# A change to a kernel

A Trainium2 kernel in Tile for eight cores. Each change is traced through the code before it is run; then its result is given, and at the end why.

## The inputs

From the reference program:

~~~python
D_MODEL = 1024
BATCH = 1
SEQ = 2048
DEPTH = 1
M_HEADS = 4
M_QK_DIM = 128
M_V_DIM = 256
M_QK_WIDTH = M_HEADS * M_QK_DIM
M_WIDTH = M_HEADS * M_V_DIM
G_HEADS = 8
G_QK_DIM = 128
G_V_DIM = 128
G_WIDTH = G_HEADS * G_V_DIM
CONV_WIDTH = 4
MIX_WIDTH = M_WIDTH + G_WIDTH
CHUNK = 64
EPS = 1e-6
IN_SPLITS = (M_QK_WIDTH, M_QK_WIDTH, M_WIDTH, M_WIDTH, M_WIDTH, M_HEADS, M_HEADS,
             3 * G_WIDTH, G_WIDTH, G_HEADS, G_HEADS)
IN_COLS = sum(IN_SPLITS)
kernel_name = "hymba_style_mlstm_gdn_hybrid"
_drawn_inputs = setup_float32
def setup_float32(seed: int = 0) -> dict:
    key = jax.random.key(0)
    ks = jax.random.split(key, 13)
    f32 = jnp.float32
    x = jax.random.normal(ks[0], (BATCH, SEQ, D_MODEL), f32)
    attn_norm = 1.0 + 0.02 * jax.random.normal(ks[1], (DEPTH, D_MODEL), f32)
    w_in = jax.random.normal(ks[2], (DEPTH, D_MODEL, IN_COLS), f32) * (D_MODEL ** -0.5)
    m_i_bias = 0.1 * jax.random.normal(ks[3], (DEPTH, M_HEADS), f32)
    m_f_bias = (jnp.linspace(3.0, 6.0, M_HEADS, dtype=f32)[None, :]
                + 0.1 * jax.random.normal(ks[4], (DEPTH, M_HEADS), f32))
    m_out_norm = 1.0 + 0.02 * jax.random.normal(ks[5], (DEPTH, M_WIDTH), f32)
    g_conv = jax.random.normal(ks[6], (DEPTH, CONV_WIDTH, 3 * G_WIDTH), f32) * (CONV_WIDTH ** -0.5)
    g_a_log = jnp.log(jax.random.uniform(ks[7], (DEPTH, G_HEADS), f32, 1.0, 16.0))
    dt = jnp.exp(jax.random.uniform(ks[8], (DEPTH, G_HEADS), f32, np.log(1e-3), np.log(1e-1)))
    g_dt_bias = dt + jnp.log(-jnp.expm1(-dt))
    g_out_norm = 1.0 + 0.02 * jax.random.normal(ks[9], (DEPTH, G_V_DIM), f32)
    w_out = jax.random.normal(ks[10], (DEPTH, MIX_WIDTH, D_MODEL), f32) * (MIX_WIDTH ** -0.5)
    final_norm = 1.0 + 0.02 * jax.random.normal(ks[11], (D_MODEL,), f32)
    return {"x": x, "attn_norm": attn_norm, "w_in": w_in, "m_i_bias": m_i_bias,
            "m_f_bias": m_f_bias, "m_out_norm": m_out_norm, "g_conv": g_conv,
            "g_a_log": g_a_log, "g_dt_bias": g_dt_bias, "g_out_norm": g_out_norm,
            "w_out": w_out, "final_norm": final_norm}
def setup_float32(seed=0):
    import zlib
    import numpy as np
    out = dict(_drawn_inputs(seed))
    spreads = {}
    factors = {'attn_norm': 3.353,
     'm_i_bias': 200.0,
     'm_out_norm': 135.992,
     'g_out_norm': 79.476,
     'final_norm': 22.525}
    for name, (base, spread) in spreads.items():
        noise = np.random.default_rng([zlib.crc32(name.encode()), seed]).standard_normal(out[name].shape)
        drawn = base * np.exp(spread * noise) if base else spread * noise
        out[name] = __import__('jax').numpy.asarray(drawn.astype(out[name].dtype))
    for name, factor in factors.items():
        out[name] = (out[name] * factor).astype(out[name].dtype)
    return out
def setup_inputs():
    return {k: jnp.asarray(v).astype(jnp.bfloat16) for k, v in setup_float32(0).items()}
~~~

## The kernel

This version passes the check below. Parts that the changes do not touch are left out, as marked.

~~~python
import math
from contextlib import ExitStack
import concourse.bass as bass
from concourse import mybir
from concourse.libnrt import PhysicalAddress, logical_to_physical_core_id
from concourse.replica_groups import get_dma_mask_from_physical
F32 = mybir.dt.float32
BF = mybir.dt.bfloat16
I32 = mybir.dt.int32
I16 = mybir.dt.int16
AF = mybir.ActivationFunctionType
OP = mybir.AluOpType
EPS = 1e-6
ALL = [list(range(8))]
LNC = -0.5 * math.log(128.0)
NEG = -1.0e9
def input_shard_spec():
    return {}
def kernel(tc, ins, outs):
    nc = tc.nc
    out = outs[0]
    ctx = ExitStack()
    V, A, G, T, SP = nc.vector, nc.scalar, nc.gpsimd, nc.tensor, nc.sync
    pid = nc.partition_id()
    h = pid // 2
    half = pid % 2
    with ExitStack() as ctx:
        cp = ctx.enter_context(tc.tile_pool(name="const", bufs=1))
        pp = ctx.enter_context(tc.tile_pool(name="psum", bufs=2, space=bass.MemoryType.PSUM))
        def C(shape, dt, name):
            return cp.tile(shape, dt, name=name)
        wp = ctx.enter_context(tc.tile_pool(name="work", bufs=2, reuse_waits="tile"))
        gctx = ExitStack()
        gp = gctx.enter_context(tc.tile_pool(name="grp", bufs=2, reuse_waits="tile"))
        wo = [C([128, 8, 1024], BF, f"wo{i}") for i in range(2)]
        def PS(shape, tag, dt=F32):
            return pp.tile(shape, dt, name=tag, tag=tag, bufs=dict(pp=3, sv=1, ek=2, rec=2)[tag])
        x = ins["x"][0]
        xv = x.rearrange("(j2 q r s) d -> q r j2 s d", j2=2, q=2, r=8)
        xs = [C([128, 1024], BF, f"xs{i}") for i in range(2)]
        nhalf = C([128, 4], F32, "nhalf")
        V.memset(nhalf[:], -0.5)
        dummy = C([128, 1], F32, "dummy")
        A.activation(dummy[:], nhalf[:, 0:1], AF.Square)
        gb = wo[1][:, 0, :]
        def load_x(eng, i, j2):
            eng.dma_start(out=xs[i][j2 * 64 : j2 * 64 + 64, :],
                          in_=xv[i, bass.ds(pid, 1), j2].rearrange("o s d -> (o s) d"))
        load_x(SP, 0, 0)
        load_x(A, 0, 1)
        SP.dma_start(out=gb, in_=ins["attn_norm"][0].partition_broadcast(128))
        load_x(A, 1, 1)
        load_x(SP, 1, 0)
        win = ins["w_in"][0].rearrange("(k p) c -> p k c", p=128)
        wgt = C([128, 8, 24], BF, "wgt")
        bia = C([128, 24], BF, "bia")
        V.memset(bia[:], 0.0)
        wG = C([128, 8, 512], BF, "wG")
        def load_wg(i):
            base = (5128, 4104, 6152, 7176)[i]
            return SP.dma_start(out=wG[:, :, i * 128 : (i + 1) * 128],
                                in_=win[:, :, bass.ds(pid * 128 + base, 128)])
        load_wg(0)
        SP.dma_start(out=wgt[:, :, 0:8], in_=win[:, :, 4096:4104])
        SP.dma_start(out=wgt[:, :, 8:24], in_=win[:, :, 8200:8216])
        gno = C([128, 1], BF, "gno")
        mno = C([128, 2], BF, "mno")
# ... lines 68 to 70 left out
        for b in range(3):
            SP.dma_start(out=cwT[:, b, :], in_=cwv[bass.ds(pid * 128, 128), b, :])
        SP.dma_start(out=alog[:], in_=ins["g_a_log"][0].partition_broadcast(128))
        SP.dma_start(out=bia[:, 16:24], in_=ins["g_dt_bias"][0].partition_broadcast(128))
        SP.dma_start(out=bia[:, 0:4], in_=ins["m_i_bias"][0].partition_broadcast(128))
        SP.dma_start(out=bia[:, 4:8], in_=ins["m_f_bias"][0].partition_broadcast(128))
        def early_loads():
            return [load_wg(1), load_wg(2)]
        wM = C([128, 8, 1024], BF, "wM")
        wov = ins["w_out"][0].rearrange("(k p) c -> p k c", p=128)
        def behind(trigger, loads):
            for ld in loads:
                tc.add_manual_dep(
                    ld.ins, trigger.ins.name,
                    mybir.DependencyInfo(mybir.DependencyClass.Sync, mybir.DependencyReason.DATA),
                    reason="weights needed later leave the DMA queues to the gather of x",
                )
        def later(ins, earlier):
            tc.add_manual_dep(
                ins.ins, earlier.ins.name,
                mybir.DependencyInfo(mybir.DependencyClass.NoSync, mybir.DependencyReason.SCHED_ONLY),
                reason="keep the queue of this engine free for more urgent work",
            )
        def late_loads():
            loads = [load_wg(3)]
            loads.append(SP.dma_start(out=gno[:], in_=ins["g_out_norm"].rearrange("o d -> d o")))
            loads.append(SP.dma_start(out=mno[:], in_=ins["m_out_norm"][0, bass.ds(h * 256, 256)].rearrange("(c p) -> p c", p=128)))
            for i, base in ((1, 512), (0, 0)):
                loads.append(SP.dma_start(out=wM[:, :, i * 128 : (i + 1) * 128],
                                          in_=win[:, :, bass.ds(h * 128 + base, 128)]))
            for i, base in enumerate((1024, 2048, 3072)):
                loads.append(SP.dma_start(out=wM[:, :, 256 + i * 256 : 512 + i * 256],
                                          in_=win[:, :, bass.ds(h * 256 + base, 256)]))
            for i in range(4):
                loads.append(SP.dma_start(out=wo[i // 2][:, (i % 2) * 4 : (i % 2) * 4 + 4, :],
                                          in_=wov[:, i * 4 : (i + 1) * 4, :]))
            return loads
        identb = C([128, 128], BF, "identb")
        G.memset(identb[:], 0.0)
        G.affine_select(out=identb[:], in_=identb[:], compare_op=OP.not_equal, fill=1.0, base=0,
                        pattern=[[-1, 128]], channel_multiplier=1)
        srcT = [wo[1][:, 4 + i, :].rearrange("p (k j s) -> p k j s", j=2, k=8) for i in range(2)]
        xnT = C([128, 4, 8, 8, 64], BF, "xnT")
        identf = C([128, 128], F32, "identf")
        V.tensor_copy(identf[:], identb[:])
# ... lines 116 to 120 left out
        par = C([128, 8], F32, "par")
        ji = C([128, 32], I32, "ji")
        hf = C([128, 1], F32, "hf")
        rm = C([128, 2], F32, "rm")
        G.iota(ji[:, 0:8], pattern=[[0, 4], [1, 2]], base=0, channel_multiplier=0)
        G.memset(rm[:], 0.0)
        G.affine_select(out=rm[:], in_=rm[:], compare_op=OP.is_ge, fill=1.0, base=63,
                        pattern=[[0, 2]], channel_multiplier=-1)
        V.tensor_copy(par[:], ji[:, 0:8])
        V.tensor_copy(hf[:], par[:, bass.ds(pid, 1)])
        V.tensor_tensor(rm[:, 0:1], rm[:, 0:1], hf[:], op=OP.is_equal)
# ... lines 132 to 140 left out
        SEL = C([128, 16, 128], BF, "SEL")
        pi = C([128, 32], I32, "pi")
        pf = C([128, 32], F32, "pf")
        jf = C([128, 32], F32, "jf")
# ... lines 145 to 158 left out
        diag = C([128, 3, 4, 128], BF, "diag")
        cwf = C([128, 3, 4], F32, "cwf")
        Npd = C([128, 8, 128], BF, "Npd")
        Td = C([128, 8, 128], BF, "Td")
        Zf = C([128, 8, 128], BF, "Zf")
# ... lines 164 to 192 left out
        def own_gates(i):
            V.tensor_copy(srcT[i][:, :, 1], tps[i][:, :, 1, :])
            for k in range(8):
                T.matmul(gog[:, i, :], lhsT=srcT[i][:, k].rearrange("p j s -> p (j s)"), rhs=wgt[:, k, :],
                         start=(i == 0 and k == 0), stop=(i == 1 and k == 7), skip_group_check=True)
        ssxs, xn_ = [], []
        warm = PS([128, 512], "pp")
        def warm_up():
            T.matmul(warm[:], lhsT=identb[:], rhs=xn_[0][:, 0:512], start=True, stop=True)
# ... lines 202 to 235 left out
        for j2 in range(2):
# ... lines 237 to 241 left out
        for c, (lo, w) in enumerate(((0, 0), (8, 0), (4, 1), (16, 0))):
# ... lines 243 to 248 left out
        with tc.collective(replica_groups=ALL, shared_outs=[xnT[:], grcv], sems=6, stream="x") as cc:
# ... lines 250 to 263 left out
            for i, snd in enumerate(sends):
                cc.wait_inc(cc.sems[i], incs[i], acquire=[grcv if snd is None else snd[0]])
        for t_ in (Npd, Td, Zf):
            last_setup = G.memset(t_[:], 0.0)
# ... lines 268 to 273 left out
        hpe = T.partition_id() % 2
        def xm(jj, k, lo, n):
            return xnF[:, bass.ds(hpe * 2 + jj, 1), k, lo : lo + n].rearrange("p o f -> p (o f)")
        coef = C([128, 2], F32, "coef")
# ... lines 278 to 296 left out
        Q = C([128, 5, 16], F32, "Q")
# ... lines 298 to 302 left out
        QH = C([128, 5, 8], F32, "QH")
# ... lines 304 to 314 left out
        RFB = C([128, 2, 128], BF, "RFB")
        RFm = C([128, 128], BF, "RFm")
        RFm2 = RFm[:].unsqueeze(1).to_broadcast([128, 2, 128])
        egq = C([128, 16], F32, "egq")
        def split3(src, i, n):
            V.tensor_copy(S3[:, i, 0:n], src)
            V.tensor_tensor(X32[:, 0:n], src, S3[:, i, 0:n], op=OP.subtract)
            V.tensor_copy(S3[:, i, 32 : 32 + n], X32[:, 0:n])
            V.tensor_tensor(S3[:, i, 64 : 64 + n], X32[:, 0:n], S3[:, i, 32 : 32 + n], op=OP.subtract)
            rps = PS([128, 128], "ek", BF)
            T.transpose(rps[:], S3[:, i, :], identb[:])
            return rps
        logs = []
        def gate_math():
            yield 0, 6000
            gr2 = grcv.rearrange("p (a b) f -> p b a f", b=2)
            V.tensor_tensor(gr2[:, 0], gr2[:, 0], gr2[:, 1], op=OP.add)
            gr3 = gr2[:, 0].rearrange("p a (j c) -> p a j c", c=4)
            pre4 = pre[:].rearrange("p c (j a) -> p c a j", a=4)
            for c in range(4):
                V.tensor_scalar(pre4[:, c], gr3[:, :, :, c], b4[:, c : c + 1], None, op0=OP.add)
            V.scalar_tensor_tensor(ab[:], z2, -1.0, z2, op0=OP.mult, op1=OP.max)
            later(A.activation(ab[:], ab[:], AF.Exp, scale=-1.0), tanh_ins[0])
            A.activation(ab[:], ab[:], AF.Ln, bias=1.0)
            V.scalar_tensor_tensor(ab[:], z2, 0.0, ab[:], op0=OP.max, op1=OP.add)
            logs.append(V.tensor_tensor(L2[:], ab[:], coef[:].unsqueeze(2).to_broadcast([128, 2, 16]), op=OP.mult))
            later(A.activation(beta[:], pre[:, 1, :], AF.Tanh, scale=0.5), tanh_ins[0])
            yield 0, 4000
            cps = PS([128, 2, 32], "ek")
# ... lines 344 to 349 left out
            V.tensor_scalar(RFB[:, 0, :], rps[:], -1.0, None, op0=OP.mult)
            V.tensor_scalar(beta[:], beta[:], 1.0, 0.5, op0=OP.add, op1=OP.mult)
            V.tensor_scalar(nga[:], gcol, -1.0, LNC, op0=OP.mult, op1=OP.add)
            A.activation(eg2[:], cs[:, :, 16:32], AF.Exp)
            V.tensor_tensor(kex[:], gl, gcol, op=OP.subtract)
# ... lines 355 to 357 left out
        def stab_math():
            V.tensor_tensor_scan(inc[:], one16[:], cs[:, 1, 0:16], 0.0, op0=OP.mult, op1=OP.add)
            V.tensor_tensor(Q[:, 2, :], inc[:], cs[:, 1, 0:16], op=OP.subtract)
            V.tensor_tensor(Q[:, 2, :], Q[:, 2, :], cs[:, 0, 0:16], op=OP.add)
            V.tensor_tensor(Q[:, 0, :], pre[:, 0, :], Q[:, 2, :], op=OP.subtract)
            yield 0, 1200
# ... lines 364 to 379 left out
            A.activation(wsd[:], wsd[:], AF.Exp)
            V.tensor_scalar(emt[:], Mh, -1.0, None, op0=OP.mult)
            yield 100, 2500
            rps = split3(emt[:], 1, 8)
            A.copy(RFm[:], rps[:])
            A.activation(fin[:], Mph, AF.Exp, scale=-1.0, bias=QH[:, 3, 0:1])
            V.tensor_tensor(emt[:], emt[:], Bh, op=OP.subtract)
            V.tensor_scalar(emt[:], emt[:], 41.0, None, op0=OP.min)
            A.activation(emt[:], emt[:], AF.Exp, scale=2.0, bias=lneps[:])
            V.tensor_scalar(ub[:], uh, LNC, None, op0=OP.add)
            V.tensor_scalar(mpb[:], Mph, LNC, None, op0=OP.add)
            yield 100, 0
        def tri_consts():
            later(V.tensor_scalar(pi[:], pi[:], 31, None, op0=OP.bitwise_and), logs[0])
            V.tensor_copy(pf[:], pi[:])
            V.tensor_copy(jf[:], ji[:])
            V.tensor_tensor(low[:], pf[:], jf[:], op=OP.is_gt)
            V.tensor_tensor(up[:], pf[:], jf[:], op=OP.is_lt)
            V.tensor_tensor(Ic[:], pf[:], jf[:], op=OP.is_equal)
            V.tensor_tensor(pi[:], pi[:], ji[:], op=OP.bitwise_xor)
            V.tensor_copy(pf[:], pi[:])
            for l in range(6):
                V.tensor_scalar(ge[:, l, :], pf[:], float(2**l), None, op0=OP.is_ge)
            V.tensor_tensor(ge[:, 0:5, :], ge[:, 0:5, :], ge[:, 1:6, :], op=OP.subtract)
            V.tensor_tensor(m0[:], ge[:, 0, :], low[:], op=OP.mult)
            for l in range(1, 5):
                V.tensor_tensor(mU[:, l, :], ge[:, l, :], up[:], op=OP.mult)
            yield 0, 0
        cb = [C([128, 516], BF, f"cb{b}") for b in range(3)]
        S32 = [C([128, 128], F32, f"S32_{i}") for i in range(2)]
        Sb = [C([128, 128], BF, f"Sb_{i}") for i in range(2)]
# ... lines 411 to 415 left out
        def gdn_kqv(g):
            kqT = gp.tile([128, 4, 2, 128], BF, name="kqT", bufs=4)
            vT = gp.tile([128, 4, 128], BF, name="vT", bufs=4)
            sqs = []
            def proj(b):
                ps = PS([128, 512], "pp")
                for k in range(8):
                    T.matmul(ps[:], lhsT=wG[:, k, b * 128 : (b + 1) * 128],
                             rhs=xnF[:, g, k, :], start=(k == 0), stop=(k == 7))
                    if k == 3:
                        yield 1050, 0
                if g == 0:
                    V.memset(cb[b][:, 0:3], 0.0)
                else:
                    V.tensor_copy(cb[b][:, 0:3], cb[b][:, 512:515])
                A.copy(cb[b][:, 3:515], ps[:])
                yield 1050, 0
            def conv(b):
                p2 = PS([128, 512], "pp")
                for t in range(4):
                    T.matmul(p2[:], lhsT=diag[:, b, t, :], rhs=cb[b][:, t : t + 512],
                             start=(t == 0), stop=(t == 3))
                th = wp.tile([128, 512], BF, name="th")
                tanh_ins.append(A.activation(th[:], p2[:], AF.Tanh, scale=0.5))
                dst = kqT[:, :, b, :] if b < 2 else vT[:]
                st[g]["silu"] = V.scalar_tensor_tensor(dst, th[:].rearrange("p (c f) -> p c f", c=4), 1.0,
                                       p2[:].rearrange("p (c f) -> p c f", c=4), op0=OP.add, op1=OP.mult)
                if b < 2:
                    sq = wp.tile([128, 4, 128], BF, name="sq", tag="sq", bufs=2)
                    G.tensor_tensor(sq[:], kqT[:, :, b, :], kqT[:, :, b, :], op=OP.mult)
                    sqs.append(sq)
            def norm2(b, ssq):
                for c in range(4):
                    T.matmul(ssq[:, c : c + 1], lhsT=sqs[b][:, c, :], rhs=onec[:], start=True, stop=True)
            yield from proj(0)
            yield from proj(1)
            conv(0)
            yield 1050, 0
            yield from proj(2)
            conv(1)
            yield 1050, 0
            conv(2)
            ssq = PS([128, 4], "rec")
            norm2(0, ssq)
            rk = gp.tile([128, 4], F32, name="rk", bufs=4)
            V.tensor_scalar(rk[:], ssq[:], 4 * EPS, None, op0=OP.add)
            G.tensor_tensor(rk[:], rk[:], nhalf[:], op=OP.pow)
            yield 1050, 0
            st[g].update(kqT=kqT, vT=vT, rk=rk, norm=norm2)
        def gdn_norm(g):
            yield 0, 2000
            ssq = PS([128, 4], "rec")
            st[g]["norm"](1, ssq)
            eq = gp.tile([128, 4], F32, name="eq", bufs=4)
            V.tensor_scalar(eq[:], ssq[:], 4 * EPS, EPS, op0=OP.add, op1=OP.mult)
            st[g].update(eq=eq)
            yield 100, 0
        def gdn_z(g):
            zt = gp.tile([128, 4, 128], BF, name="zt", bufs=4)
            zp = PS([128, 4, 128], "pp")
            for c in range(4):
                for k in range(8):
                    T.matmul(zp[:, c, :], lhsT=xnF[:, g, k, c * 128 : (c + 1) * 128],
                             rhs=wG[:, k, 384:512], start=(c == 0 and k == 0), stop=(c == 3 and k == 7),
                             skip_group_check=True)
                yield 540, 0
            th = wp.tile([128, 4, 128], BF, name="thz", tag="th")
            A.activation(th[:], zp[:], AF.Tanh, scale=0.5)
            V.scalar_tensor_tensor(zt[:], th[:], 1.0, zp[:], op0=OP.add, op1=OP.mult)
            st[g]["zt"] = zt
            yield 0, 0
        sup = [{} for _ in range(2)]
        def blocks(t, b):
            return t[32 * b : 32 * b + 32, :, 32 * b : 32 * b + 32]
        def bc8(m):
            return m.unsqueeze(1).to_broadcast([m.shape[0], 8, 32])
        def gdn_pre(g):
            kqT, vT, rk = st[g]["kqT"], st[g]["vT"], st[g]["rk"]
            u = sup[g // 2]
            if g % 2 == 0:
                u["Np"] = gp.tile([128, 8, 128], BF, name="Np", bufs=2)
            Np = u["Np"]
            o = 4 * (g % 2)
            sc = gp.tile([128, 4, 4], F32, name="sc", bufs=4)
            sc0 = V.tensor_tensor(sc[:, 0, :], beta[:, g * 4 : g * 4 + 4], rk[:], op=OP.mult)
            later(sc0, st[g]["silu"])
            V.tensor_scalar(sc[:, 1, :], sc[:, 0, :], 0.5, None, op0=OP.mult)
            V.scalar_tensor_tensor(sc[:, 2, :], sc[:, 0, :], -1.0, rk[:], op0=OP.mult, op1=OP.mult)
            V.tensor_tensor(sc[:, 3, :], sc[:, 2, :], eg[:, g * 4 : g * 4 + 4], op=OP.mult)
            AT = gp.tile([128, 4, 128], BF, name="AT", bufs=4)
            for c in range(4):
                cc = g * 4 + c
                E = PS([128, 512], "ek")
# ... lines 509 to 513 left out
                EN = wp.tile([128, 128], BF, name="EN")
                EA = wp.tile([128, 128], BF, name="EA")
# ... lines 516 to 522 left out
        def gdn_rows(g):
            kqT, vT, sc, u, o = st[g]["kqT"], st[g]["vT"], st[g]["sc"], sup[g // 2], 4 * (g % 2)
            if g % 2 == 0:
                u["kan"] = gp.tile([128, 8, 128], BF, name="kan", bufs=1)
# ... lines 527 to 530 left out
            EW = wp.tile([128, 4, 128], BF, name="EW", tag="th")
# ... lines 532 to 537 left out
            ke = gp.tile([128, 4, 128], BF, name="ke", bufs=4)
            vb = gp.tile([128, 4, 128], BF, name="vb", bufs=4)
            def bc(a):
                return a.unsqueeze(2).to_broadcast([128, 4, 128])
# ... lines 542 to 546 left out
        def gdn_solve(s_):
            u = sup[s_]
            Np = u["Np"]
            Ra = u["Ra"] = gp.tile([128, 8, 128], BF, name="Ra")
# ... lines 551 to 554 left out
            Tc = gp.tile([128, 8, 32], BF, name="Tc", bufs=1)
            Rc = gp.tile([128, 8, 32], BF, name="Rc", bufs=1)
            Zc = gp.tile([128, 8, 32], BF, name="Zc", bufs=1)
# ... lines 558 to 561 left out
            V.tensor_tensor(Tc[:], Tc[:], bc8(Ic[:]), op=OP.add)
            def expand(dst, src):
                for b in range(4):
                    (G if b % 2 else V).tensor_copy(blocks(dst, b), src[32 * b : 32 * b + 32])
# ... lines 566 to 604 left out
            Z6 = gp.tile([128, 8, 64], BF, name="Z6", bufs=1)
# ... lines 606 to 615 left out
            for i in range(2):
# ... lines 617 to 620 left out
                WTn = gp.tile([128, 4, 128], BF, name="WTn", bufs=3)
# ... lines 622 to 624 left out
        def gdn_rec(g):
            t = st[g]
            y = gp.tile([128, 4, 128], BF, name="y", bufs=1)
            for c in range(4):
# ... lines 629 to 633 left out
                vnb = wp.tile([128, 128], BF, name="vnb")
# ... lines 635 to 643 left out
                ss = wp.tile([128, 1], F32, name="ss")
                jk = wp.tile([128, 128], BF, name="jk", bufs=1)
                A.activation(jk[:], o[:], AF.Square, scale=1.0 / math.sqrt(128.0), accum_out=ss[:])
                t1 = wp.tile([128, 1], F32, name="t1")
# ... lines 648 to 655 left out
            yT = gp.tile([128, 4, 128], BF, name="yT", bufs=1)
            V.tensor_scalar(yT[:], yp[:], gsc[:], None, op0=OP.mult)
            dst = dG[:, g % 2, :, g // 2, :]
            with tc.collective(replica_groups=ALL, shared_outs=[dst], sems=1, stream="g") as cc_:
# ... lines 660 to 662 left out
                )
                cc_.wait_inc(cc_.sems[0], inc_, acquire=[dst])
            yield 260, 0
        mqk = C([128, 2, 1024], BF, "mqk")
# ... lines 667 to 677 left out
        def m_state():
            for c in range(8):
# ... lines 680 to 685 left out
                qk = wp.tile([128, 256], BF, name="qk")
# ... lines 687 to 696 left out
                T.matmul(kv[:], lhsT=ksr[:, c, :], rhs=v1[:, c, 0:257], start=True, stop=True)
                later(G.tensor_copy(Cb[:, c, :], C32[c % 2][:]), last_setup)
                V.scalar_tensor_tensor(C32[(c + 1) % 2][:], C32[c % 2][:], dcy[:, c : c + 1], kv[:],
                                       op0=OP.mult, op1=OP.add)
                yield 270, 0
            V.tensor_copy(csend[:], C32[0][:])
            with tc.collective(replica_groups=ALL, shared_outs=[cex], sems=1, stream="m") as cc_:
                inc_ = cc_.remote_dma_broadcast_einops(cex, csend[:], remote_sem=cc_.sems[0],
                                                       repeat="R p f -> S p R f")
                cc_.wait_inc(cc_.sems[0], inc_, acquire=[cex])
            yield 0, 0
        def cfix(c):
            return V.scalar_tensor_tensor(Cb[:, c, :], cin[:], fin[:, c : c + 1], Cb[:, c, :], op0=OP.mult, op1=OP.add)
        def m_cin():
            yield 0, 4000
            V.tensor_scalar(cin[:], cex[:, bass.ds(h * 2, 1), :].rearrange("p o f -> p (o f)"), hf[:], None,
                            op0=OP.mult)
            cfix(0)
            cfix(1)
            yield 0, 800
        gates_ = {}
        def m_gate(c):
# ... lines 719 to 721 left out
            E = PS([128, 384], "ek")
# ... lines 723 to 726 left out
            EP = wp.tile([128, 128], BF, name="EP")
            W = wp.tile([128, 128], BF, name="W")
# ... lines 729 to 734 left out
            for k in range(8):
                T.matmul(oz[:], lhsT=xm(jj, k, m * 128, 128),
                         rhs=wM[:, k, 512:1024], start=(k == 0), stop=(k == 7))
                if k == 3:
                    yield 1050, 0
            th = wp.tile([128, 512], BF, name="thm", tag="th")
            A.activation(th[:], oz[:], AF.Tanh, scale=0.5)
            zt = wp.tile([128, 256], BF, name="ztm")
            V.scalar_tensor_tensor(zt[:], th[:, 256:512], 1.0, oz[:, 256:512], op0=OP.add, op1=OP.mult)
            gate = wp.tile([128, 256], BF, name="gate", bufs=8)
            V.scalar_tensor_tensor(gate[:], th[:, 0:256], 1.0, zt[:], op0=OP.add, op1=OP.mult)
            gates_[c] = gate
            yield 1050, 0
        def m_fin(c):
# ... lines 749 to 753 left out
            qT, P, gate = mqk[:, 0, c * 128 : (c + 1) * 128], mqk[:, 1, c * 128 : (c + 1) * 128], gates_[c]
            num = PS([128, 257], "rec" if t_r[3].done else "ek")
            T.matmul(num[:], lhsT=P, rhs=v1[:, c, 0:257], start=True, stop=False)
            T.matmul(num[:], lhsT=qT, rhs=Cb[:, c, :], start=False, stop=True)
            ss = wp.tile([128, 1], F32, name="ssm")
            jk = wp.tile([128, 256], BF, name="jkm", bufs=1)
            A.activation(jk[:], num[:, 0:256], AF.Square, scale=1.0 / 16.0, accum_out=ss[:])
            d = wp.tile([128, 2], F32, name="dm")
            A.activation(d[:, 0:1], num[:, 256:257], AF.Square, scale=math.sqrt(EPS))
            G.tensor_scalar(ss[:], d[:, 0:1], emt[:, c : c + 1], ss[:], op0=OP.max, op1=OP.add)
            G.tensor_tensor(ss[:], ss[:], nhalf[:, 0:1], op=OP.pow)
            ym = wp.tile([128, 256], BF, name="ym")
            V.scalar_tensor_tensor(ym[:], num[:, 0:256], ss[:], gate[:], op0=OP.mult, op1=OP.mult)
            yield 260, 2600
            yp = PS([128, 2, 128], "sv", BF)
            for b in range(2):
                T.transpose(yp[:, b, :], ym[:, b * 128 : (b + 1) * 128], identb[:])
            for b in range(2):
                A.activation(yTm[jj][:, b, m * 128 : (m + 1) * 128], yp[:, b, :], AF.Copy, scale=msc[:, b : b + 1])
            yield 130, 0
        def m_send(p):
            dst = dM[:, p]
            with tc.collective(replica_groups=ALL, shared_outs=[dst], sems=1, stream="m") as cc_:
                inc_ = cc_.remote_dma_broadcast_einops(
                    dst, yTm[p][:, :, :], remote_sem=cc_.sems[0],
                    rearrange="R p c (S f) -> S p c R f",
                )
                cc_.wait_inc(cc_.sems[0], inc_, acquire=[dst])
            yield 0, 0
        outv = out[0].rearrange("(j r s) d -> j s r d", j=4, r=8)
        zzs, zfs, obs, fnb = [], [], [], []
        flat = "p a f -> p (a f)"
        spots = [wG[:].rearrange(flat)[:, r * 1024 : (r + 1) * 1024] for r in range(4)]
        spots += [Td[:].rearrange(flat), Npd[:].rearrange(flat), Zf[:].rearrange(flat),
                  diag[:].rearrange("p b t f -> p (b t f)")[:, 0:1024]]
        land = [spots, [wM[:, r, :] for r in range(8)]]
        whole = [[wG[:], Td[:], Npd[:], Zf[:], diag[:]], [wM[:]]]
        def late_pool():
            gctx.close()
            lp = ctx.enter_context(tc.tile_pool(name="late", bufs=1, reuse_waits="tile"))
            fnb.append(lp.tile([128, 1024], BF, name="fnb"))
            SP.dma_start(out=fnb[0][:], in_=ins["final_norm"][:].partition_broadcast(128))
            for p in range(2):
                zzs.append(lp.tile([128, 1024], F32, name=f"zz{p}"))
                zfs.append(lp.tile([128, 1024], F32, name=f"zf{p}"))
                obs.append(lp.tile([128, 1024], BF, name=f"ob{p}"))
            return
            yield
        acc = {}
        last_mm = [None]
        segs = ((0, 448), (448, 896), (896, 1024))
        def out_g(p):
            acc[p] = [PS([128, hi - lo], ("rec", "rec", "ek")[i] if p else "pp") for i, (lo, hi) in enumerate(segs)]
            for n, (lo, hi) in enumerate(segs):
                for r in range(8):
                    mm = T.matmul(acc[p][n][:], lhsT=dG[:, p, r].rearrange("p j s -> p (j s)"),
                             rhs=wo[1][:, r, lo:hi], start=(r == 0), stop=False)
                    if p == 1:
                        later(mm, last_mm[0])
                yield (hi - lo) * 4, 0
        def out_proj(p):
            zz, ob, zf = zzs[p], obs[p], zfs[p]
            ss = wp.tile([128, 3], F32, name="sso")
            rs = wp.tile([128, 1], F32, name="rso")
            for i, (lo, hi) in enumerate(segs):
                cols = slice(lo, hi)
                ps = acc[p][i][:]
                for k in range(8):
                    hh, c = divmod(k, 2)
                    mm = T.matmul(ps, lhsT=dM[:, p, c, 2 * hh : 2 * hh + 2].rearrange("p r s -> p (r s)"),
                             rhs=wo[0][:, k, cols], start=False, stop=(k == 7))
                last_mm[0] = mm
                V.tensor_tensor(zz[:, cols], ps, xs[p][:, cols], op=OP.add)
                A.activation(ob[:, cols], zz[:, cols], AF.Square, scale=1.0 / 32.0, accum_out=ss[:, i : i + 1])
                if i == 1:
                    G.tensor_scalar(rs[:], ss[:, 0:1], ss[:, 1:2], EPS, op0=OP.add, op1=OP.add)
                if i != 1:
                    gain = slice(0 if i == 0 else segs[1][0], hi)
                    V.tensor_tensor(zf[:, gain], zz[:, gain], fnb[0][:, gain], op=OP.mult)
                yield (hi - lo) * 4, 0
            G.tensor_tensor(rs[:], rs[:], ss[:, 2:3], op=OP.add)
            G.tensor_tensor(rs[:], rs[:], nhalf[:, 0:1], op=OP.pow)
            V.tensor_scalar(ob[:, 0:640], zf[:, 0:640], rs[:], None, op0=OP.mult)
            A.activation(ob[:, 640:1024], zf[:, 640:1024], AF.Copy, scale=rs[:])
            to_rank0(p, ob)
            halves = [(slice(j2 * 64, (j2 + 1) * 64), outv[p + 2 * j2]) for j2 in range(2)]
            for rows, dst in halves:
                SP.dma_start(out=dst[:, 0, :], in_=ob[rows])
            for rows, dst in halves:
                if p == 1:
                    SP.dma_start(out=dst[:, 1:8, :], in_=wM[rows, 1:8, :])
                    continue
                SP.dma_start(out=dst[:, 1:4, :],
                             in_=wG[rows].rearrange("p a f -> p (a f)")[:, 1024:4096].rearrange("p (r d) -> p r d", r=3))
                for r in range(4, 8):
                    SP.dma_start(out=dst[:, r, :], in_=spots[r][rows])
            yield 0, 0
        def to_rank0(p, ob):
            with tc.collective(replica_groups=ALL, shared_outs=whole[p], sems=1, stream=f"o{p}") as cc_:
                for arm in tc.SwitchCoreId([mybir.EngineType.Pool]):
                    rank = arm.logical % 8
                    first = arm.logical - rank
                    node = arm.pa.node_id if hasattr(arm.pa, "node_id") else arm.node_id_4
                    phys0 = logical_to_physical_core_id(first, arm.node_id_4)
                    pa0 = PhysicalAddress.from_phys(phys0, node_id=arm.node_id_4)
                    if rank > 0:
                        cc_.remote_dma(
                            land[p][rank], ob[:], remote_sem=cc_.sems[0],
                            pid=pa0.pnc, routing_id=pa0.rid,
                            dma_engine_mask=get_dma_mask_from_physical(int(arm) % 128, phys0),
                        )
                    else:
                        cc_.wait_entry_barrier(synchronizes=whole[p])
                        total = 0
                        for r in range(1, 8):
                            src = logical_to_physical_core_id(first + r, arm.node_id_4)
                            total += bin(get_dma_mask_from_physical(src, phys0)).count("1")
                        cc_.wait_inc(cc_.sems[0], total, acquire=whole[p])
        def chain(*gens):
            for g_ in gens:
                yield from g_() if callable(g_) else g_
        class Task:
            def __init__(self, gen, after=()):
                self.gen, self.after, self.ready, self.done = gen, after, 0.0, False
        t_g = Task(gate_math())
        t_b = Task(stab_math(), [t_g])
        t_c = Task(tri_consts(), [t_g])
        t_p = [Task(gdn_kqv(g)) for g in range(4)]
        t_n = [Task(gdn_norm(g), [t_p[g]]) for g in range(4)]
        t_z = [Task(gdn_z(g), [t_p[g]]) for g in range(4)]
        t_e = [Task(gdn_pre(g), [t_n[g], t_g]) for g in range(4)]
        t_w = [Task(gdn_rows(g), [t_e[g]]) for g in range(4)]
        t_s = [Task(gdn_solve(s_), t_e[2 * s_ : 2 * s_ + 2]) for s_ in range(2)]
        t_r = [Task(gdn_rec(g), [t_s[g // 2], t_z[g]]) for g in range(4)]
        for g in range(1, 4):
            t_p[g].after = [t_p[g - 1]]
            t_e[g].after.append(t_e[g - 1])
            t_w[g].after.append(t_w[g - 1])
            t_r[g].after.append(t_r[g - 1])
        t_w[2].after.append(t_s[0])
        t_s[0].after.append(t_c)
        t_m = Task(m_state(), [t_b, t_p[3]])
        def m_gates():
            for c in range(8):
                while not mq_done[c]:
                    yield 0, 500
                yield from m_gate(c)
        t_mg = Task(m_gates(), [t_b, t_p[3]])
        t_x = Task(m_cin(), [t_m])
        t_f = [Task(m_fin(c), [t_x]) for c in range(8)]
        for c in range(2, 8):
            t_f[c].after.append(t_f[c - 2])
        t_h = [Task(m_send(p), t_f[4 * p : 4 * p + 4]) for p in range(2)]
        t_h[1].after.append(t_h[0])
        def arrival(ns):
            yield 0, ns
        t_l = Task(late_pool(), [t_r[3]])
        t_a = [Task(arrival(4000), [t_h[0]]), Task(arrival(6000), [t_h[1]]),
               Task(arrival(6000), [t_r[2]]), Task(arrival(6000), [t_r[3]])]
        t_og = [Task(out_g(0), [t_l, t_a[2], t_mg]), Task(out_g(1), [t_l, t_a[3], t_mg, t_f[6], t_f[7]])]
        t_o = [Task(out_proj(0), [t_a[0], t_og[0]]), Task(out_proj(1), [t_a[1], t_og[1]])]
        t_o[1].after.append(t_o[0])
        t_og[1].after.append(t_o[0])
        order = [*t_n, t_r[0], t_r[1], t_r[2], t_r[3], t_s[0], t_s[1], *t_e, t_g, t_b, t_c, t_p[0], t_p[1], t_w[0], t_w[1], t_p[2], t_w[2], t_w[3], t_p[3],
                 t_z[0], t_z[1], t_m, t_x, *t_h, *t_f, t_z[2], t_z[3], t_mg, t_l, *t_a, *t_o, *t_og]
        weave = tc.manual_schedule(engines={mybir.EngineType.PE})
        weave.__enter__()
        now = 0.0
        while order:
            able = [t for t in order if all(a.done for a in t.after)]
            pick = next((t for t in able if t.ready <= now), None)
            if pick is None:
                pick = min(able, key=lambda t: t.ready)
                now = pick.ready
            step = next(pick.gen, None)
            if step is None:
                pick.done = True
                order.remove(pick)
            else:
                now += step[0]
                if weave and not t_m.done and now > 24000:
                    weave.__exit__(None, None, None)
                    weave = None
                pick.ready = now + step[1]
~~~

## The check

Each version is built for the chip and then run in the instruction-level simulator with its race detector on. The run must end, and the outputs must be finite and agree with the reference within bounds. A version can fail by a data race, a semaphore race, a deadlock, NaN or inf, wrong values, a read of memory that it has not written, or a refusal by the build. The simulator fills memory that was never written with NaN and refuses most reads of bytes that still belong to an earlier tile. Tile gives a tile its slot at its first write; tiles of one tag take their slots in the order in which the code first writes them, while other ready work may be reordered; a deadlock over slots is found when the kernel is built. The race detector takes semaphore waits and drains, with what follows from them, as order. Queue order serves between TensorE's matmuls and transposes, except in the row-tile case below; on another engine it does not order a compute instruction's write after an earlier compute instruction's read, whatever the distance. It also counts as data races, when nothing orders them, two engines on one PSUM bank and 32-partition quadrant, reads included; two matmuls from different row tiles of one tiling mode into one bank and quadrant; and two Pool instructions in which different Q7 cores both read or both write the same 16 partitions, the cores being counted from each operand's start partition. A wait on an engine's compute instruction covers its earlier compute instructions. Most reads of SBUF or PSUM bytes last written under another tensor's name are refused, padding included.

## Change 1, to the kernel above

~~~diff
--- before.py
+++ after.py
@@ -38,7 +38,7 @@
         x = ins["x"][0]
         xv = x.rearrange("(j2 q r s) d -> q r j2 s d", j2=2, q=2, r=8)
         xs = [C([128, 1024], BF, f"xs{i}") for i in range(2)]
-        nhalf = C([128, 4], F32, "nhalf")
+        nhalf = C([128, 8], F32, "nhalf")
         V.memset(nhalf[:], -0.5)
         dummy = C([128, 1], F32, "dummy")
         A.activation(dummy[:], nhalf[:, 0:1], AF.Square)
@@ -392,7 +392,7 @@
         def tri_consts():
             later(V.tensor_scalar(pi[:], pi[:], 31, None, op0=OP.bitwise_and), logs[0])
             V.tensor_copy(pf[:], pi[:])
-            V.tensor_copy(jf[:], ji[:])
+            later(V.tensor_copy(jf[:], ji[:]), logs[0])
             V.tensor_tensor(low[:], pf[:], jf[:], op=OP.is_gt)
             V.tensor_tensor(up[:], pf[:], jf[:], op=OP.is_lt)
             V.tensor_tensor(Ic[:], pf[:], jf[:], op=OP.is_equal)
@@ -459,7 +459,7 @@
             norm2(0, ssq)
             rk = gp.tile([128, 4], F32, name="rk", bufs=4)
             V.tensor_scalar(rk[:], ssq[:], 4 * EPS, None, op0=OP.add)
-            G.tensor_tensor(rk[:], rk[:], nhalf[:], op=OP.pow)
+            G.tensor_tensor(rk[:], rk[:], nhalf[:, 0:4], op=OP.pow)
             yield 1050, 0
             st[g].update(kqT=kqT, vT=vT, rk=rk, norm=norm2)
         def gdn_norm(g):
@@ -781,28 +781,29 @@
                 cc_.wait_inc(cc_.sems[0], inc_, acquire=[dst])
             yield 0, 0
         outv = out[0].rearrange("(j r s) d -> j s r d", j=4, r=8)
-        zzs, zfs, obs, fnb = [], [], [], []
-        flat = "p a f -> p (a f)"
-        spots = [wG[:].rearrange(flat)[:, r * 1024 : (r + 1) * 1024] for r in range(4)]
-        spots += [Td[:].rearrange(flat), Npd[:].rearrange(flat), Zf[:].rearrange(flat),
-                  diag[:].rearrange("p b t f -> p (b t f)")[:, 0:1024]]
-        land = [spots, [wM[:, r, :] for r in range(8)]]
-        whole = [[wG[:], Td[:], Npd[:], Zf[:], diag[:]], [wM[:]]]
+        zzs, obs, fnb, jko = [], [], [], []
+        ROW = 1032
+        flat = [wM[:].rearrange("p k c -> p (k c)"), xnT[:].rearrange("p j k r s -> p (j k r s)")]
+        whole = [wM[:], xnT[:]]
+        land = [f[:, 0 : 7 * ROW].rearrange("p (r f) -> p r f", r=7) for f in flat]
+        sums = [f[:, 0 : 7 * ROW].bitcast(F32).rearrange("p (r f) -> p r f", r=7)[:, :, 512:515] for f in flat]
         def late_pool():
             gctx.close()
             lp = ctx.enter_context(tc.tile_pool(name="late", bufs=1, reuse_waits="tile"))
             fnb.append(lp.tile([128, 1024], BF, name="fnb"))
             SP.dma_start(out=fnb[0][:], in_=ins["final_norm"][:].partition_broadcast(128))
+            jko.append(lp.tile([128, 448], BF, name="jko"))
             for p in range(2):
                 zzs.append(lp.tile([128, 1024], F32, name=f"zz{p}"))
-                zfs.append(lp.tile([128, 1024], F32, name=f"zf{p}"))
-                obs.append(lp.tile([128, 1024], BF, name=f"ob{p}"))
+                obs.append(lp.tile([128, ROW], BF, name=f"ob{p}"))
             return
             yield
         acc = {}
         last_mm = [None]
         segs = ((0, 448), (448, 896), (896, 1024))
         def out_g(p):
+            G.memset(land[p][:, :, 1024:ROW], 0.0)
+            G.memset(obs[p][:, 1024:ROW], 0.0)
             acc[p] = [PS([128, hi - lo], ("rec", "rec", "ek")[i] if p else "pp") for i, (lo, hi) in enumerate(segs)]
             for n, (lo, hi) in enumerate(segs):
                 for r in range(8):
@@ -812,9 +813,8 @@
                         later(mm, last_mm[0])
                 yield (hi - lo) * 4, 0
         def out_proj(p):
-            zz, ob, zf = zzs[p], obs[p], zfs[p]
-            ss = wp.tile([128, 3], F32, name="sso")
-            rs = wp.tile([128, 1], F32, name="rso")
+            zz, ob = zzs[p], obs[p]
+            ss = ob[:, 1024:1030].bitcast(F32)
             for i, (lo, hi) in enumerate(segs):
                 cols = slice(lo, hi)
                 ps = acc[p][i][:]
@@ -824,32 +824,40 @@
                              rhs=wo[0][:, k, cols], start=False, stop=(k == 7))
                 last_mm[0] = mm
                 V.tensor_tensor(zz[:, cols], ps, xs[p][:, cols], op=OP.add)
-                A.activation(ob[:, cols], zz[:, cols], AF.Square, scale=1.0 / 32.0, accum_out=ss[:, i : i + 1])
-                if i == 1:
-                    G.tensor_scalar(rs[:], ss[:, 0:1], ss[:, 1:2], EPS, op0=OP.add, op1=OP.add)
-                if i != 1:
-                    gain = slice(0 if i == 0 else segs[1][0], hi)
-                    V.tensor_tensor(zf[:, gain], zz[:, gain], fnb[0][:, gain], op=OP.mult)
+                jk = jko[0]
+                A.activation(jk[:, 0 : hi - lo], zz[:, cols], AF.Square, scale=1.0 / 32.0, accum_out=ss[:, i : i + 1])
+                V.tensor_tensor(ob[:, cols], zz[:, cols], fnb[0][:, cols], op=OP.mult)
                 yield (hi - lo) * 4, 0
-            G.tensor_tensor(rs[:], rs[:], ss[:, 2:3], op=OP.add)
-            G.tensor_tensor(rs[:], rs[:], nhalf[:, 0:1], op=OP.pow)
-            V.tensor_scalar(ob[:, 0:640], zf[:, 0:640], rs[:], None, op0=OP.mult)
-            A.activation(ob[:, 640:1024], zf[:, 640:1024], AF.Copy, scale=rs[:])
             to_rank0(p, ob)
-            halves = [(slice(j2 * 64, (j2 + 1) * 64), outv[p + 2 * j2]) for j2 in range(2)]
-            for rows, dst in halves:
-                SP.dma_start(out=dst[:, 0, :], in_=ob[rows])
-            for rows, dst in halves:
-                if p == 1:
-                    SP.dma_start(out=dst[:, 1:8, :], in_=wM[rows, 1:8, :])
-                    continue
-                SP.dma_start(out=dst[:, 1:4, :],
-                             in_=wG[rows].rearrange("p a f -> p (a f)")[:, 1024:4096].rearrange("p (r d) -> p r d", r=3))
-                for r in range(4, 8):
-                    SP.dma_start(out=dst[:, r, :], in_=spots[r][rows])
+            yield 0, 0
+        def out_write(p):
+            ob = obs[p]
+            ss = ob[:, 1024:1030].bitcast(F32)
+            rs = wp.tile([128, 8], F32, name="rso")
+            V.tensor_tensor(rs[:, 0:7], sums[p][:, :, 0], sums[p][:, :, 1], op=OP.add)
+            V.scalar_tensor_tensor(rs[:, 0:7], rs[:, 0:7], EPS, sums[p][:, :, 2], op0=OP.add, op1=OP.add)
+            V.tensor_tensor(rs[:, 7:8], ss[:, 0:1], ss[:, 1:2], op=OP.add)
+            V.scalar_tensor_tensor(rs[:, 7:8], rs[:, 7:8], EPS, ss[:, 2:3], op0=OP.add, op1=OP.add)
+            G.tensor_tensor(rs[:], rs[:], nhalf[:], op=OP.pow)
+            def scale(r, on_act):
+                t = land[p][:, r, 0:1024] if r < 7 else ob[:, 0:1024]
+                if on_act:
+                    A.activation(t, t, AF.Copy, scale=rs[:, r : r + 1])
+                else:
+                    V.tensor_scalar(t, t, rs[:, r : r + 1], None, op0=OP.mult)
+            for lo, hi in ((0, 2), (2, 4), (4, 7), (7, 8)):
+                for r in range(lo, hi):
+                    scale(r, r in (3, 6))
+                for j2 in range(2):
+                    rows = slice(j2 * 64, (j2 + 1) * 64)
+                    dst = outv[p + 2 * j2]
+                    if lo == 7:
+                        SP.dma_start(out=dst[:, 0, :], in_=ob[rows, 0:1024])
+                    else:
+                        SP.dma_start(out=dst[:, lo + 1 : hi + 1, :], in_=land[p][rows, lo:hi, 0:1024])
             yield 0, 0
         def to_rank0(p, ob):
-            with tc.collective(replica_groups=ALL, shared_outs=whole[p], sems=1, stream=f"o{p}") as cc_:
+            with tc.collective(replica_groups=ALL, shared_outs=[whole[p]], sems=1, stream=f"o{p}") as cc_:
                 for arm in tc.SwitchCoreId([mybir.EngineType.Pool]):
                     rank = arm.logical % 8
                     first = arm.logical - rank
@@ -857,18 +865,19 @@
                     phys0 = logical_to_physical_core_id(first, arm.node_id_4)
                     pa0 = PhysicalAddress.from_phys(phys0, node_id=arm.node_id_4)
                     if rank > 0:
-                        cc_.remote_dma(
-                            land[p][rank], ob[:], remote_sem=cc_.sems[0],
-                            pid=pa0.pnc, routing_id=pa0.rid,
-                            dma_engine_mask=get_dma_mask_from_physical(int(arm) % 128, phys0),
-                        )
+                        for lo, hi in (segs[0], segs[1], (segs[2][0], ROW)):
+                            cc_.remote_dma(
+                                land[p][:, rank - 1, lo:hi], ob[:, lo:hi], remote_sem=cc_.sems[0],
+                                pid=pa0.pnc, routing_id=pa0.rid,
+                                dma_engine_mask=get_dma_mask_from_physical(int(arm) % 128, phys0),
+                            )
                     else:
-                        cc_.wait_entry_barrier(synchronizes=whole[p])
+                        cc_.wait_entry_barrier(synchronizes=[whole[p]])
                         total = 0
                         for r in range(1, 8):
                             src = logical_to_physical_core_id(first + r, arm.node_id_4)
-                            total += bin(get_dma_mask_from_physical(src, phys0)).count("1")
-                        cc_.wait_inc(cc_.sems[0], total, acquire=whole[p])
+                            total += 3 * bin(get_dma_mask_from_physical(src, phys0)).count("1")
+                        cc_.wait_inc(cc_.sems[0], total, acquire=[whole[p]])
         def chain(*gens):
             for g_ in gens:
                 yield from g_() if callable(g_) else g_
@@ -914,8 +923,9 @@
         t_o = [Task(out_proj(0), [t_a[0], t_og[0]]), Task(out_proj(1), [t_a[1], t_og[1]])]
         t_o[1].after.append(t_o[0])
         t_og[1].after.append(t_o[0])
+        t_ow = [Task(out_write(0), [t_o[0]]), Task(out_write(1), [t_o[1]])]
         order = [*t_n, t_r[0], t_r[1], t_r[2], t_r[3], t_s[0], t_s[1], *t_e, t_g, t_b, t_c, t_p[0], t_p[1], t_w[0], t_w[1], t_p[2], t_w[2], t_w[3], t_p[3],
-                 t_z[0], t_z[1], t_m, t_x, *t_h, *t_f, t_z[2], t_z[3], t_mg, t_l, *t_a, *t_o, *t_og]
+                 t_z[0], t_z[1], t_m, t_x, *t_h, *t_f, t_z[2], t_z[3], t_mg, t_l, *t_a, *t_o, *t_og, *t_ow]
         weave = tc.manual_schedule(engines={mybir.EngineType.PE})
         weave.__enter__()
         now = 0.0
~~~

### Trace

1. Hunks in order.
   - `nhalf` widens from 4 to 8 columns.
   - The `jf` copy gets a NoSync edge to `logs[0]`.
   - `rk` uses `nhalf[:, 0:4]`.
   - The landing moves to `wM` (p=0) and `xnT` (p=1), in seven rows of 1032 bf16, with three fp32 sums in columns 1024:1030. `late_pool` drops `zf`, adds `jko` and widens `ob` to 1032.
   - `out_g` gains two Pool memsets.
   - `out_proj` sends unnormalised data; a new `out_write` normalises and stores.
   - `to_rank0` sends three pieces per rank, and the count is tripled.
   - `t_ow` joins the schedule.

2. Small hunks. `V.memset(nhalf[:], -0.5)` fills all 8 columns, so `rs[:]` and `nhalf[:]` are both [128,8]. The `rk` and `m_fin` uses are sliced. `later(V.tensor_copy(jf...), logs[0])` joins two Vector instructions. `t_c` follows `t_g`, so `logs` is filled, and `logs[0]` needs nothing from `jf` in the printed lines. Closed.

3. Landing shapes. `wM` has 8·1024 = 8192 elements a partition and `xnT` has 4·8·8·64 = 16384; 7·1032 = 7224 fits both. As fp32 there are 3612 elements, 516 a row; 512:515 is bytes 2048 to 2060, which are bf16 columns 1024:1030. The row pitch of 2064 bytes is a multiple of 4, so every fp32 start is aligned. `ss` starts at byte 2048 of `ob`, also aligned. The Trainium skill's page on SBUF asks only that an operand start at a multiple of its element size.

4. Is anything still reading `wM` or `xnT` when the memset is emitted? `out_g(0)` follows `t_l`, `t_a[2]` and `t_mg`. `t_mg` finishes only after `m_gate(7)`, the last printed reader of `wM[:, k, 512:1024]` and of `xm`. `m_gates` also waits for `mq_done[c]` for all eight c. Where `mq_done` is set, and whether the k and v projections of `m_state` precede it, lies in left-out lines. The printed kv matmul of `m_state` reads `ksr` and `v1`, not `wM`. Earlier reads are ordered by Tile's WAR tracking. For p=1, `t_og[1]` follows `t_o[0]` and `t_f[7]`, hence `t_m` through `t_x`; `xnT` has no printed reader left by then.

5. Can a peer write rank 0's landing too early? The collective names `shared_outs=[whole[p]]`, and rank 0 runs `wait_entry_barrier(synchronizes=[whole[p]])`, as before with other buffers. The memset and all reads of `wM` are traced before the collective, so they come under the same handshake. For `xnT`, the earlier collective on stream "x" was acquired before its data was read. Nothing printed writes `xnT` remotely afterwards.

6. Semaphore count. Each sender issues pieces 0:448, 448:896 and 896:1032, all with 128 partitions and one mask. Rank 0 sums `3 * bin(mask).count("1")` over r = 1..7 and waits once for the total, so no partial value can release it. One wait, one semaphore per p. Union of the pieces: 1032 columns, none twice.

7. Bytes read on ranks 1 to 7, where nothing lands. `out_write` runs on every rank. The `sums` columns were zeroed by `G.memset(land[p][:, :, 1024:ROW], 0.0)`, so rs = EPS^-0.5 = 1000, finite. Columns 0:1024 hold old `wM` or `xnT` data under the same name: `wM` is wholly loaded (0:256 plus three blocks of 256), and `xnT` comes from the gather. Products with 1000 stay finite. Those ranks stored non-result rows before, too. Closed by the memset.

8. Written bits of `ob`. The tail piece sends 1024:1032: `accum_out` writes 1024:1030 in three trips (i = 0, 1, 2), and the Pool memset in `out_g` covers 1030:1032. `obs` is filled by `t_l`, which precedes `t_og`. Fp32 halves viewed as bf16 may look like NaN, but the piece is a same-dtype copy with no arithmetic; the receiver reads fp32.

9. Arithmetic. Each `ss` column is a partial sum of (zz/32)², so the three add up to the mean of squares over 1024. Rows 0 to 6 add sums 0 and 1, then EPS and sum 2; column 7 does the same from own `ss`. The -0.5 power yields the norm factor. `ob` holds zz·gain in bf16, scaled and rounded again: a second rounding of about 2^-9 relative, small. Row r of `land` is rank r+1 and goes to `dst[:, r+1]`; groups (0,2), (2,4), (4,7) store ranks 1 to 7, and (7,8) stores `ob` at rank 0. `outv[p + 2 * j2]` agrees with `xv[i, pid, j2]`.

10. Is `ob` overwritten while still being sent? On ranks above 0, `scale(7, False)` writes `ob[:, 0:1024]` in place after `to_rank0` issued remote reads of it. Previously `ob` was only read after the send. No printed local wait covers it; `remote_sem` counts at rank 0. The remote DMA names `ob[:, lo:hi]` as its input, and Tile adds WAR edges from traced accesses. The kernel already relies on this for send sources: `yT` has `bufs=1` and is rewritten by the next `gdn_rec`. That send sits outside a `SwitchCoreId` arm, so the support is good but not complete. A miss here would be a data race.

11. Deadlock. Rank 0's Pool waits for the p=0 sends; peers need rank 0's readiness, which follows its `out_g(0)` memset, already earlier. The `land[1]` memset comes after that wait, and peers' p=0 sends do not need it. `out_write(0)` on rank 0 blocks only on those sends. No cycle.

12. Engine legality and space. Pool touches only SBUF; Vector reads one PSUM operand (`ps`). `jko` is shared by both p under tracked WAW. The late pool shrinks: two `zf` tiles (8 KiB) leave, 896 bytes of `jko` enter.

13. Weighing. No printed line shows a certain fault. The riskiest new access is the in-place scaling of `ob` after its remote send, closed by Tile's tracking of the DMA's named source; a race there is the leading alternative. Next is the `wM` memset against unseen `m_state` reads, closed by `mq_done` and dependency tracking. The forecast is a pass.

Verdict before the run: it passes the check (chance of passing: 66 in 100).

### Result

The version produced NaN or inf.

~~~text
concourse.bass_interp.WorkerFailure: Worker process crashed during simulation: 2 (exit code 1), 6 (exit code 1), 8 (exit code 1)
Worker 2 raised bass_rust.NonfiniteError: ob0_2489 has 2 nan elements, 0.011488970588235293%
(The other workers' errors are in this exception's `raised`, and on stderr.)
~~~

## Trying a fix

Worker 2 reports 2 NaN elements in `ob0_2489`; the other workers' errors are not printed. Two is 0.011489 percent of 17408, which is 128 x 136: the tail piece `ob[:, 896:1032]` in `to_rank0`. A whole column of NaN would give at least 128. Columns 1024:1030 hold three fp32 sums, so each partition has three low halves, 384 in all. Such a half read as bf16 is NaN when its eight exponent bits are ones and its fraction is not zero, about once in 256, so one or two are expected. Step 8 saw this but assumed that a copy goes unchecked. The change set it off by sending the fp32 bytes as bf16. The repair names the tail as fp32 on both sides for both p. Rounding the sums would cost precision; a fourth send is unnecessary.

~~~diff
--- before.py
+++ after.py
@@ -787,5 +787,6 @@
         whole = [wM[:], xnT[:]]
         land = [f[:, 0 : 7 * ROW].rearrange("p (r f) -> p r f", r=7) for f in flat]
-        sums = [f[:, 0 : 7 * ROW].bitcast(F32).rearrange("p (r f) -> p r f", r=7)[:, :, 512:515] for f in flat]
+        land32 = [f[:, 0 : 7 * ROW].bitcast(F32).rearrange("p (r f) -> p r f", r=7) for f in flat]
+        sums = [f[:, :, 512:515] for f in land32]
         def late_pool():
             gctx.close()
@@ -867,6 +868,10 @@
                     if rank > 0:
                         for lo, hi in (segs[0], segs[1], (segs[2][0], ROW)):
+                            to, frm = land[p][:, rank - 1, lo:hi], ob[:, lo:hi]
+                            if hi == ROW:
+                                to = land32[p][:, rank - 1, lo // 2 : hi // 2]
+                                frm = frm.bitcast(F32)
                             cc_.remote_dma(
-                                land[p][:, rank - 1, lo:hi], ob[:, lo:hi], remote_sem=cc_.sems[0],
+                                to, frm, remote_sem=cc_.sems[0],
                                 pid=pa0.pnc, routing_id=pa0.rid,
                                 dma_engine_mask=get_dma_mask_from_physical(int(arm) % 128, phys0),
~~~

As fp32 the tail is 68 elements: 64 pairs of bf16 results, three sums and a zero. A pair is NaN or inf only if its upper bf16 is, and those are finite. Bytes, masks, the three sends and the tripled total stay as they were; 448:516 is the same range. New is an fp32 view as a remote operand. The first fault may hide a race on `ob`, rewritten by `scale` after the send, so some doubt remains. Chance of passing: 73 in 100.

The patched version passed the check.

The run confirms that the value check objected to the bf16 view of the tail: it passes once that piece is named as fp32. The patched version was not run on a chip. The patch only quiets the check, since the same bytes move to the same places under the same three sends and count. It gives up nothing of the change, and since `to_rank0` serves both `p`, no other place needs mending.

## Why change 1 failed

The simulator checks the source of a `remote_dma` at the dtype that the send names, although a copy does no arithmetic. That rule is read from the message and from the passing run. The Trainium skill's page on DMA gives copy as memcpy, with a cast where the dtypes differ.

Before the change `ob` held only bf16 results when it was sent, and the fp32 sums lay in a tile of their own, `sso`, which was never sent.

On a chip the bf16 send would move the same bytes and the receiver's `sums` would read whole fp32 values, so only the checker objects.

The trace in hindsight. Step 8 went wrong. It wrote "Fp32 halves viewed as bf16 may look like NaN, but the piece is a same-dtype copy with no arithmetic", and so assumed that the simulator tests values only in arithmetic. That holds for the bytes, not for the check, whose list of failures names NaN or inf and does not limit them to arithmetic. Counting the lower halves on seven senders and two `p` would have shown that a hit was close to certain.

Steps 6 and 11 are also loose: `cc_.wait_inc` only declares the count and holds no engine, so "Rank 0's Pool waits for the p=0 sends" is false, and the claim that the `land[1]` memset comes after that wait loses its ground. Rank 0's later accesses to `whole[p]`, and the end of the kernel, wait for the count; no deadlock follows either way.

The race that step 10 feared, in-place scaling of `ob` after the send, did not show: those lines stand unchanged in the patched version, and the checker does not object to them.

To carry over. When a change packs fp32 values into a bf16 tile and sends the tile, check the dtype that each transfer names: the simulator judges the bytes as that dtype, and the lower half of an fp32 value can read as a bf16 NaN.
